# A change to a kernel

A Trainium2 kernel in raw Bass. Each change is traced through the code before it is run; then its result is given, and at the end why.

## The inputs

From the reference program:

~~~python
D_MODEL = 1024
BATCH = 1
SEQ = 256
DEPTH = 2
DEC_BATCH = 8
DEC_SEQ = 8
PAST_LEN = 2048
PAGE_SIZE = 128
D_MIX = 2 * D_MODEL
HG_WIDTH = D_MIX // 2
HG_KDIM = 128
HG_HEADS = HG_WIDTH // HG_KDIM
HG_VDIM = HG_WIDTH // HG_HEADS
HG_CHUNK = 32
LB_FLOOR = 1e-30
M_DINNER = D_MIX - HG_WIDTH
M_HEADDIM = 64
M_HEADS = M_DINNER // M_HEADDIM
M_DSTATE = 128
M_GROUPS = 2
CONV_W = 4
CONV_DIM = M_DINNER + 2 * M_GROUPS * M_DSTATE
M_CHUNK = 64
DT_MIN = 0.001
DT_MAX = 0.1
D_FF = 2816
EPS = 1e-6
PROJ_SIZES = (HG_HEADS * HG_KDIM, HG_HEADS * HG_KDIM, HG_HEADS * HG_VDIM, HG_HEADS * HG_VDIM, M_DINNER, CONV_DIM, M_HEADS)
D_PROJ = sum(PROJ_SIZES)
PROJ_SPLITS = tuple(int(s) for s in np.cumsum(PROJ_SIZES)[:-1])
kernel_name = "hymba_hgrn2_mamba2_macaron_step"
_drawn_inputs = setup_inputs
def setup_inputs(seed: int = 0) -> dict:
    key = jax.random.key(seed)
    ks = jax.random.split(key, 24)
    f32 = jnp.float32
    def nrm(k, shape, fan):
        return jax.random.normal(k, shape, f32) * (fan ** -0.5)
    def gauss(k, shape, s=1.0):
        return jax.random.normal(k, shape, f32) * s
    dt = jnp.exp(jax.random.uniform(ks[9], (DEPTH, M_HEADS), f32) * (math.log(DT_MAX) - math.log(DT_MIN)) + math.log(DT_MIN))
    return {
        "x_prompt": gauss(ks[0], (BATCH, SEQ, D_MODEL)),
        "x_sample": gauss(ks[1], (DEC_BATCH, DEC_SEQ, D_MODEL)),
        "state_hgrn": gauss(ks[2], (DEPTH, DEC_BATCH, HG_HEADS, HG_KDIM, HG_VDIM), 0.5),
        "state_ssm": gauss(ks[3], (DEPTH, DEC_BATCH, M_HEADS, M_HEADDIM, M_DSTATE), 0.5),
        "state_conv": gauss(ks[4], (DEPTH, DEC_BATCH, CONV_W - 1, CONV_DIM)),
        "w_in": nrm(ks[5], (DEPTH, D_MODEL, D_PROJ), D_MODEL),
        "hg_lb_logits": gauss(ks[6], (DEPTH, HG_HEADS * HG_KDIM)),
        "conv_w": nrm(ks[7], (DEPTH, CONV_W, CONV_DIM), CONV_W),
        "conv_b": gauss(ks[8], (DEPTH, CONV_DIM), 0.02),
        "dt_bias": dt + jnp.log(-jnp.expm1(-dt)),
        "a_log": jnp.log(jax.random.uniform(ks[10], (DEPTH, M_HEADS), f32, minval=1.0, maxval=16.0)),
        "d_skip": 1.0 + gauss(ks[11], (DEPTH, M_HEADS), 0.1),
        "hg_norm_w": 1.0 + gauss(ks[12], (DEPTH, HG_WIDTH), 0.05),
        "ssm_norm_w": 1.0 + gauss(ks[13], (DEPTH, M_DINNER), 0.05),
        "w_out": nrm(ks[14], (DEPTH, D_MIX, D_MODEL), D_MIX),
        "ffn1_w_gate": nrm(ks[15], (DEPTH, D_MODEL, D_FF), D_MODEL),
        "ffn1_w_up": nrm(ks[16], (DEPTH, D_MODEL, D_FF), D_MODEL),
        "ffn1_w_down": nrm(ks[17], (DEPTH, D_FF, D_MODEL), D_FF),
        "ffn2_w_gate": nrm(ks[18], (DEPTH, D_MODEL, D_FF), D_MODEL),
        "ffn2_w_up": nrm(ks[19], (DEPTH, D_MODEL, D_FF), D_MODEL),
        "ffn2_w_down": nrm(ks[20], (DEPTH, D_FF, D_MODEL), D_FF),
        "norm_gain": 1.0 + gauss(ks[21], (DEPTH, 6, D_MODEL), 0.05),
    }
def setup_inputs(seed=0):
    import zlib
    import numpy as np
    out = dict(_drawn_inputs(seed))
    spreads = {}
    factors = {}
    for name, (base, spread) in spreads.items():
        noise = np.random.default_rng([zlib.crc32(name.encode()), seed]).standard_normal(out[name].shape)
        drawn = base * np.exp(spread * noise) if base else spread * noise
        out[name] = __import__('jax').numpy.asarray(drawn.astype(out[name].dtype))
    for name, factor in factors.items():
        out[name] = (out[name] * factor).astype(out[name].dtype)
    return out
~~~

## The kernel

This version passes the check below. Parts that the changes do not touch are left out, as marked.

~~~python
from contextlib import ExitStack
import concourse.bass as bass
from concourse import mybir
F32 = mybir.dt.float32
F32R = mybir.dt.float32r
I32 = mybir.dt.int32
U8 = mybir.dt.uint8
ACT = mybir.ActivationFunctionType
ALU = mybir.AluOpType
ds = bass.ds
P = 128
LAYERS = 2
D = 1024
DT_ = D // P
SEQ = 256
NB, SL = 8, 8
NS = NB * SL
T = SEQ + NS
FF = 2816
FT = FF // P
KD = 128
HH_ = 8
HG = 4
MH, HD = 16, 64
PAIRS = MH // 2
CT = 12
# ... lines 27 to 29 left out
XBW = PADP + NB * PADS
# ... lines 31 to 39 left out
U_IN = U_DOWN1 + FT // 2
U_OUT = U_IN + 26
U_UP2 = U_OUT + 8
U_DOWN2 = U_UP2 + FT
UNITS = U_DOWN2 + FT // 2
LEVELS = (1, 2, 4, 8, 16, 32, 64)
SLOT_HEADS = (2, 1, 1)
# ... lines 47 to 53 left out
TILES = ((0, 128), (128, 128), (256, 64))
TURNS = (0, 2, 1)
# ... lines 56 to 60 left out
    def __init__(self, ctx, nc, name, per_layer, before=0):
        self.sem = ctx.enter_context(nc.semaphore(name))
        self.per_layer, self.before = per_layer, before
    def after(self, l, n):
        return l * self.per_layer + (n + self.before)
# ... lines 66 to 68 left out
def build(nc, a, o, ctx):
    base = (nc.sbuf_base + 31) // 32 * 32
    top = nc.sbuf_usable_end
    def place(name, shape, dtype, at):
        size = 4 if dtype in (F32, F32R, I32) else 1
        n = size
        for s in shape[1:]:
            n *= s
        assert at + n <= top, (name, at + n, top)
        return nc.alloc_sbuf_tensor_at(name, shape, dtype, offset=at), (at + n + 31) // 32 * 32
# ... lines 79 to 84 left out
    at_hh = at
# ... lines 86 to 108 left out
    DTR, _ = place("DTR", [MH, T], F32, at_cumt)
# ... lines 110 to 137 left out
    YROW, _ = place("YROW", [P, 3, D], F32, at_sg)
# ... lines 139 to 142 left out
    PRE1, _ = place("PRE1", [P, HG, T], F32, at_hh + 8 * T * 4)
    KF1, _ = place("KF1", [P, HG, T], F32, at_hh + 12 * T * 4)
    QF1, _ = place("QF1", [P, HG, T], F32, at_hl + 8 * T * 4)
    VF1, _ = place("VF1", [P, HG, T], F32, at_hl + 12 * T * 4)
    GO1, _ = place("GO1", [P, HG, T], F32, at_hl + 4 * T * 4)
# ... lines 148 to 150 left out
    SQO, _ = place("SQO", [P, HG, T], F32, at_w)
    FS, _ = place("FS", [P, HG, T], F32, at_w)
    RTO, _ = place("RTO", [P, T], F32, at_w + HG * T * 4)
    QM, _ = place("QM", [P, 2, HG, P], F32, e)
    VF0, e = place("VF0", [P, HG, T], F32, e)
    PROJ = ((PRE0, KF0, QF0, VF0, GO0), (PRE1, KF1, QF1, VF1, GO1))
# ... lines 157 to 164 left out
    tail = 16 * T * 4
# ... lines 166 to 173 left out
    ACC0, _ = place("ACC0", [P, 4, XBW], F32, at_acc)
    ACC1, ea = place("ACC1", [P, 4, XBW], F32, at_apr)
    ACC2, ea = place("ACC2", [P, 4, XBW], F32, ea)
    assert ea <= at_ktok
# ... lines 178 to 180 left out
    XC, e = place("XC", [P, CT, T], F32, e)
    Z, _ = place("Z", [P, PAIRS, T], F32, at_hl + 8 * T * 4)
    at_dtx = e
    DTX, e = place("DTX", [P, 3, MH * HD], F32, e)
    BTOK, ebt = place("BTOK", [P, 3, 2 * P], F32, e)
    GM, em = place("GM", [P, 3, 2, P], F32, at_hh + tail + NB * KD * 4)
    assert em <= at_hl
    CROW, ec = place("CROW", [NB * 3 * 4, CT * P // 4], F32, at_hh + tail + (NB + HG) * KD * 4)
    assert ec <= at_hl
    CS, _ = place("CS", [P, CT, 27], F32, at_ktok)
    SIN2, e6 = place("SIN2", [P, NB, KD], F32, at_acc)
    WXB, e6 = place("WXB", [P, MH * HD], F32, e6)
    assert e6 <= at_acc + 2 * 4 * XBW * 4
# ... lines 194 to 200 stand in the diff
    ST, _ = place("ST", [P, 2, 2, 2, P], F32, ebt)
    STS, e7 = place("STS", [NS, 2, 2, NS], F32, e6)
    DEC, e7 = place("DEC", [P, 2, NB], F32, e7)
    ECX, e7 = place("ECX", [P, 2, MH], F32, e7)
    assert e7 <= at_acc + 2 * 4 * XBW * 4
    YX, e4 = place("YX", [P, 2, 2, HD], F32, at_xh)
# ... lines 207 to 214 stand in the diff
    def gain(l, i, k):
        return PALL[:, l, C_GAIN + 8 * i + k:C_GAIN + 8 * i + k + 1]
    def col(c):
        return PAR[:, c:c + 1]
    def sig(name, per_layer=0, before=0):
        return Signal(ctx, nc, name, per_layer, before)
# ... lines 221 to 233 left out
    unit_done = sig("unit_done", UNITS, 2)
# ... lines 235 to 273 left out
    hs_stored = tuple(sig(f"hs_stored{s}", 2 * 16 * n, 16) for s, n in enumerate(SLOT_HEADS))
# ... lines 275 to 301 left out
    rem_ready = sig("rem_ready", 3)
# ... lines 303 to 308 left out
    z_ready = sig("z_ready", 4)
    acc_ready = sig("acc_ready", CT)
    tap_ready = sig("tap_ready", 3 * CT)
    xc_ready = sig("xc_ready", 6)
    cs_ready = sig("cs_ready", 2)
    csturn_ready = sig("csturn_ready", 1)
    co_ready = sig("co_ready", 1)
    co_stored = sig("co_stored", 32)
# ... lines 317 to 323 stand in the diff
    ht1p_ready = sig("ht1p_ready", 1)
    ht1_ready = sig("ht1_ready", 1)
    span_ready = sig("span_ready", 2 * PAIRS)
    seg_ready = sig("seg_ready", PAIRS)
    e_ready = sig("e_ready", 4 * PAIRS)
    st_ready = sig("st_ready", 2 * PAIRS)
    ms_in = tuple(sig(f"ms_in{s}", 16 * n) for s, n in enumerate((3, 3, 2)))
    ms_stored = tuple(sig(f"ms_stored{s}", 16 * n, 16) for s, n in enumerate((3, 3, 2)))
# ... lines 332 to 334 left out
    cm_ready = sig("cm_ready", 3)
# ... lines 336 to 358 left out
    def unit(u0, i=None, step=2):
        if i is None:
            return u0 % 2, u0, u0 // 2
        return u0 % 2, i * step + u0, i * (step // 2) + u0 // 2
    @block.sync
    def _(sp):
        sp.dma_start(XROW[:, 0:2, :], a["x_prompt"][0].rearrange("(n p) d -> p n d", p=P)).then_inc(x_rows_in.sem, 16)
        sp.dma_start(XROW[0:NS, 2, :], a["x_sample"].rearrange("b t d -> (b t) d")).then_inc(x_rows_in.sem, 16)
        def fetch_columns(l, w, u, c0):
            slot, n, _ = u
# ... lines 369 to 371 left out
        def fetch_rows(l, w, u, r0):
            slot, n, _ = u
            sp.wait_ge(lo_ready.sem, lo_ready.after(l, n) + (1 - 2))
            src = w[ds(l, 1), ds(r0, 256), :].rearrange("o (k p) c -> p (o k) c", p=P)
            sp.dma_start(RAW[:, slot, :].rearrange("p (k c) -> p k c", c=D), src).then_inc(raw_landed[slot].sem, 16)
# ... lines 377 to 396 left out
        for l in range(LAYERS):
            ffn(l, U_UP1, U_DOWN1, "ffn1_w_gate", "ffn1_w_up", "ffn1_w_down")
            for g in range(2):
                for c, c0 in enumerate((COL_F, COL_Q, COL_V, COL_GO)):
                    for s in range(2):
                        fetch_columns(l, a["w_in"], unit(U_IN + 2 * c + s, g, 8), g * 512 + (c0 + 256 * s))
            for first, n, c0 in ((U_IN + 16, 3, COL_X), (U_IN + 22, 2, COL_Z)):
                for i in range(n):
                    for s in range(2):
                        fetch_columns(l, a["w_in"], unit(first + s, i), i * 512 + (c0 + 256 * s))
            for s in hs_stored:
                sp.wait_ge(s.sem, s.after(l, s.per_layer))
            ssm_state_in(l, 0)
            ssm_state_in(l, 1)
            for i in range(2):
                fetch_rows(l, a["w_out"], unit(U_OUT, i), i * 512)
                fetch_rows(l, a["w_out"], unit(U_OUT + 1, i), i * 512 + 256)
            sp.wait_ge(xc_ready.sem, xc_ready.after(l, 2))
            ssm_state_in(l, 2)
            for i in range(PAIRS):
                ssm_states_out(l, i)
                if i + 3 < PAIRS:
                    ssm_state_in(l, i + 3)
            for i in range(2):
                fetch_rows(l, a["w_out"], unit(U_OUT + 4, i), i * 512 + 1024)
                fetch_rows(l, a["w_out"], unit(U_OUT + 5, i), i * 512 + 1280)
            ffn(l, U_UP2, U_DOWN2, "ffn2_w_gate", "ffn2_w_up", "ffn2_w_down")
        for c in range(4):
            d = slice(2 * P * c, 2 * P * c + 2 * P)
            sp.wait_ge(yout_ready.sem, 2 * c + 2)
            sp.dma_start(o["y_prompt"][0, :, d].rearrange("(n p) d -> p n d", p=P), YROW[:, 0:2, d]).then_inc(y_stored.sem, 16)
            sp.dma_start(o["y_sample"].rearrange("b t d -> (b t) d")[:, d], YROW[0:NS, 2, d]).then_inc(y_stored.sem, 16)
        sp.wait_ge(y_stored.sem, 128)
    @block.gpsimd
    def _(pool):
        nc.gpsimd.iota(IT[:], pattern=[[1, P]], base=0, channel_multiplier=0).then_inc(iota_done.sem, 1)
        nc.gpsimd.iota(IS[:], pattern=[[0, P]], base=0, channel_multiplier=1).then_inc(iota_done.sem, 1)
        nc.gpsimd.iota(IBK[:], pattern=[[-SL, NB]], base=0, channel_multiplier=1).then_inc(iota_done.sem, 1)
        def blocked(src, n):
            return (src.rearrange("p (o v) -> p o v", o=1).broadcast_to([NS, NB // 2, n]),
                    BLK4[:].rearrange("p (b o) -> p b o", o=1).broadcast_to([NS, NB // 2, n]))
        def parted_queries(l, g):
# ... lines 439 to 441 left out
            for r in range(2):
                c = slice(SL * r, SL * r + SL)
                nc.gpsimd.tensor_copy(
                    QM[:, r].rearrange("p h (j c) -> p h j c", c=32)[:, :, :, c],
                    W[:, 0, :, SEQ:T].rearrange("p h (j c) -> p h j c", c=2 * SL)[:, :, :, c]).then_inc(qm_ready.sem, 1)
        def hgrn(l, g):
            if g == 0:
                pool.wait_ge(unit_done.sem, unit_done.after(l, U_IN + 1))
# ... lines 450 to 456 left out
            for h in range(HG):
# ... lines 458 to 470 left out
                nc.gpsimd.tensor_tensor(
                    s[:], s[:],
                    PROJ[g][0][:, h, SEQ + SL - 1:T:SL].rearrange("p (b o) -> p b o", o=1).broadcast_to([P, NB, KD]),
                    ALU.mult).then_inc(decayed.sem, 1)
        def blocked_keys(g):
            nc.gpsimd.tensor_tensor(
                BMK[:], BTOK[0:NS, 2, g * P:(g + 1) * P].rearrange("p (o v) -> p o v", o=1).broadcast_to([NS, NB // 2, P]),
                BLK4[:].rearrange("p (b o) -> p b o", o=1).broadcast_to([NS, NB // 2, P]), ALU.mult).then_inc(bmk_ready.sem, 1)
        def mamba(l):
            pool.wait_ge(xb_ready.sem, xb_ready.after(l, 12))
            pool.wait_ge(upd_ready.sem, upd_ready.after(l, 8))
            nc.gpsimd.tensor_tensor(CS[:, :, 0:3], XB[:, :, SEQ:PADP],
                                    ONES[:, 0:1].rearrange("p (a b) -> p a b", a=1).broadcast_to([P, CT, 3]),
                                    ALU.mult).then_inc(cs_ready.sem, 1)
# ... lines 485 to 492 stand in the diff
                nc.gpsimd.tensor_tensor(
                    WX[0:tn, n, :].rearrange("p (h d) -> p h d", d=HD),
# ... lines 495 to 512 stand in the diff
                s = SIN[i % 3]
                nc.gpsimd.tensor_tensor(
                    s[:], s[:],
                    DEC[:, i % 2].rearrange("p (b o) -> p b o", o=1).broadcast_to([P, NB, P]),
                    ALU.mult).then_inc(sdecayed.sem, 1)
                if i == 3:
                    pool.wait_ge(supd_ready.sem, supd_ready.after(l, 4))
                    blocked_keys(1)
# ... lines 521 to 537 left out
    def _(act):
        def copy(out, in_, scale=1.0):
            return nc.scalar.activation(out, in_, ACT.Copy, scale=scale)
        def split_hi(l, u):
            slot, n, k = u
            act.wait_ge(raw_landed[slot].sem, raw_landed[slot].after(l, k * 16 + 16))
            act.wait_ge(unit_done.sem, unit_done.after(l, n) + (1 - 2))
            copy(WH[:, slot, :], RAW[:, slot, :]).then_inc(hi_ready.sem, 1)
        def ahead(u):
            return u[0], u[1] + 2, u[2] + 1
# ... lines 548 to 560 left out
        for s in (s2_stored, *hs_stored, *ms_stored, *sp_stored):
            copy(FREE[:], EPST[:]).then_inc(s.sem, 16)
            act.wait_ge(s.sem, 16)
        for n in (0, 2):
            t0, tn = TILES[n]
# ... lines 566 to 580 left out
        def pre_norm(l, i):
# ... lines 582 to 591 left out
            if i == 1:
                for c in range(4):
                    act.wait_ge(xn_ready.sem, xn_ready.after(l, 2 * c + 2))
                    copy(XH[:, 2 * c:2 * c + 2], XN[:, 2 * c:2 * c + 2]).then_inc(xh_ready.sem, 1)
        def post_norm(l, i, last_unit):
            nc.scalar.preload_act_table_set("natural_log_exp_and_others")
            for m in range(DT_):
                if m < DT_ - 1:
                    act.wait_ge(bank_done.sem, bank_done.after(l, 7 * i + m + 1))
                else:
                    act.wait_ge(unit_done.sem, unit_done.after(l, last_unit + 1))
# ... lines 603 to 608 left out
        def ffn(l, f, up, down):
            def pair(j, par, gate, up_):
                act.wait_ge(unit_done.sem, unit_done.after(l, gate[1]) + 1)
                split_hi(l, ahead(gate))
                act.wait_ge(gr_ready.sem, gr_ready.after(l, j) + 1)
                nc.scalar.activation(SG[:, par], SG[:, par], ACT.Silu).then_inc(sg_ready.sem, 1)
                split_hi(l, ahead(up_))
                act.wait_ge(h_ready.sem, h_ready.after(l, j) + 1)
                copy(HH[:, ds(j * 2 - 22 * f, 2), :], HF[:, par]).then_inc(hh_ready.sem, 1)
# ... lines 618 to 620 left out
            act.wait_ge(unit_done.sem, unit_done.after(l, up + 20) + 1)
            split_hi(l, unit(up + 22))
            act.wait_ge(gr_ready.sem, gr_ready.after(l, 11 * f + 11))
            nc.scalar.activation(SG[:, 0], SG[:, 0], ACT.Silu).then_inc(sg_ready.sem, 1)
            split_hi(l, unit(up + 23))
            act.wait_ge(h_ready.sem, h_ready.after(l, 11 * f + 11))
            copy(HH[:, 20:22, :], HF[:, 0]).then_inc(hh_ready.sem, 1)
# ... lines 628 to 635 left out
        def hgrn_state_in(l, g, h):
            s = h % 3
            act.wait_ge(hs_stored[s].sem, hs_stored[s].after(l, 16 * (g * SLOT_HEADS[s] + h // 3)))
# ... lines 639 to 641 left out
        def projected(l, g, c):
            u = unit(U_IN + 8 * g + c)
            act.wait_ge(unit_done.sem, unit_done.after(l, u[1]) + 1)
# ... lines 645 to 657 left out
            elif c < 4:
                copy(qf[:, h], ps, QSCALE).then_inc(q_ready.sem, 1)
            elif c < 6:
                copy(vf[:, h], ps).then_inc(v_ready.sem, 1)
            else:
                nc.scalar.activation(go[:, h], ps, ACT.Silu).then_inc(go_ready.sem, 1)
        def conv_input(l, j):
            u = unit(U_IN + 16 + j)
            act.wait_ge(unit_done.sem, unit_done.after(l, u[1]) + 1)
# ... lines 667 to 669 left out
            copy(XB[:, 2 * j:2 * j + 2, CW - 1:PADP], PS[:, 6:8, 0:SEQ]).then_inc(xb_ready.sem, 1)
            copy(XB[:, 2 * j:2 * j + 2, PADP:].rearrange("p c (b j) -> p c b j", j=PADS)[:, :, :, CW - 1:],
                 PS[:, 6:8, SEQ:T].rearrange("p c (b j) -> p c b j", j=SL)).then_inc(xb_ready.sem, 1)
        def values(l, g):
            for j, n in enumerate(TURNS):
                tn = TILES[n][1]
                act.wait_ge(vturn_ready.sem, vturn_ready.after(l, g * 3 + j + 1))
                copy(VTOK[0:tn, n, :], PS[0:tn, 4 + j % 2, :]).then_inc(vtok_ready.sem, 1)
        def newest_tap(l, q):
# ... lines 679 to 682 left out
            for c in range(4):
                k = 4 * q + c
                nc.scalar.activation(ACC[q][:, c, 0:CVW], XB[:, k, CW - 1:XBW], ACT.Identity, bias=col(C_CB + k),
                                     scale=col(C_CW + 3 * CT + k)).then_inc(acc_ready.sem, 1)
        def conv_silu(l, q):
            act.wait_ge(tap_ready.sem, tap_ready.after(l, 12 * q + 12))
            nc.scalar.activation(XC[:, 4 * q:4 * q + 4, 0:SEQ], ACC[q][:, :, 0:SEQ], ACT.Silu).then_inc(xc_ready.sem, 1)
            nc.scalar.activation(
                XC[:, 4 * q:4 * q + 4, SEQ:].rearrange("p c (b j) -> p c b j", j=SL),
                ACC[q][:, :, PADP:].rearrange("p c (b j) -> p c b j", j=PADS)[:, :, :, 0:SL], ACT.Silu).then_inc(xc_ready.sem, 1)
        def gate(l, j):
            u = unit(U_IN + 22 + j)
            act.wait_ge(unit_done.sem, unit_done.after(l, u[1]) + 1)
            split_hi(l, ahead(u))
            b = 4 if j == 1 else 6
            nc.scalar.activation(Z[:, 2 * j:2 * j + 2, :], PS[:, b:b + 2, 0:T], ACT.Silu).then_inc(z_ready.sem, 1)
        def hgrn(l, g):
# ... lines 700 to 710 left out
            if g == 1:
                act.wait_ge(cturn_ready.sem, cturn_ready.after(l, 1))
                for c in range(3):
                    copy(XB[:, c::3, PADP:].rearrange("p q (b j) -> p q b j", j=PADS)[:, :, :, 0:CW - 1],
                         PS[:, 5, c * 96:(c + 1) * 96].rearrange("p (b j q) -> p q b j", b=NB, q=4)).then_inc(pads_ready.sem, 1)
            for j, n in enumerate(TURNS):
                tn = TILES[n][1]
                act.wait_ge(kturn_ready.sem, kturn_ready.after(l, g * 3 + j + 1))
                copy(KTOK[0:tn, n, :], PS[0:tn, j, :]).then_inc(ktok_ready.sem, 1)
# ... lines 720 to 722 left out
            copy(S1[:], PS[:, 4, :].rearrange("p (h v) -> p h v", v=KD)).then_inc(s1_ready.sem, 1)
# ... lines 724 to 726 left out
            for h in range(HG):
# ... lines 728 to 735 left out
                act.dma_start(o["hgrn_sample"][ds(l, 1), :, ds(g * 4 + h, 1)].rearrange("o b h k v -> k (o b h) v"),
                              HSIN[g][h % 3][:]).then_inc(hs_stored[h % 3].sem, 16)
# ... lines 738 to 748 left out
            if g == 1:
                act.wait_ge(hs_stored[2].sem, hs_stored[2].after(l, 16))
            copy(HH[:, 4 * g:4 * g + 4, :], SQO[:]).then_inc(ohh_ready.sem, 1)
# ... lines 752 to 764 left out
        def mamba(l):
            act.wait_ge(ohl_ready.sem, ohl_ready.after(l, 2))
            conv_silu(l, 0)
            gate(l, 1)
            act.wait_ge(remp_ready.sem, remp_ready.after(l, 1))
            for k, (r, n) in enumerate(ROWS):
                nc.scalar.activation(REM[r, n], PS[r, 1, 0:48].rearrange("p (n h) -> p n h", h=MH)[:, n], ACT.Exp).then_inc(rem_ready.sem, 1)
            nc.scalar.activation(REM[:, 3], PS[:, 1, 48:64], ACT.Exp).then_inc(rem_ready.sem, 1)
            nc.scalar.activation(ECX[:], PS[:, 1, 80:144].rearrange("p (n c) -> p n c", c=32)[:, :, 0:MH], ACT.Exp).then_inc(ecx_ready.sem, 1)
            for r in (slice(0, MH), slice(32, 32 + MH)):
                copy(CUMT[r, :], PS[r, 0, 0:T]).then_inc(cum_ready.sem, 1)
            for r, n in ROWS:
                copy(CUMS[r, n], PS[r, 1, 64:112].rearrange("p (n h) -> p n h", h=MH)[:, n]).then_inc(cum_ready.sem, 1)
            conv_silu(l, 1)
            gate(l, 2)
            act.wait_ge(xc_ready.sem, xc_ready.after(l, 4))
            conv_silu(l, 2)
            act.wait_ge(hs_stored[2].sem, hs_stored[2].after(l, 32))
            act.wait_ge(csturn_ready.sem, csturn_ready.after(l, 1))
            copy(CO[:].rearrange("p (b c) -> p b c", b=3), PS[0:27, 0:3, :]).then_inc(co_ready.sem, 1)
# ... lines 785 to 791 stand in the diff
                                     ).then_inc(e_ready.sem, 1)
                act.wait_ge(span_ready.sem, span_ready.after(l, 2 * i + 2))
                nc.scalar.activation(STS[:, i % 2].rearrange("p h t -> p (h t)"), STS[:, i % 2].rearrange("p h t -> p (h t)"), ACT.Exp
                                     ).then_inc(e_ready.sem, 1)
                if i > 1:
                    act.wait_ge(sdecayed.sem, sdecayed.after(l, i - 1))
# ... lines 798 to 810 stand in the diff
                if i:
                    act.wait_ge(yx_raw.sem, yx_raw.after(l, i))
                copy(HTS[:].rearrange("p (c b) n -> p c (b n)", c=2), PS[:, 6:8, :]).then_inc(hts_ready.sem, 1)
                act.wait_ge(yx_raw.sem, yx_raw.after(l, i + 1))
                if i:
                    act.wait_ge(y_ready.sem, y_ready.after(l, i))
                for s in range(2):
                    for h in range(2):
                        c = P * s + HD * h
                        copy(YX[:, s, h], PS[:, 1, c:c + HD], ECX[:, s, 2 * i + h:2 * i + h + 1]).then_inc(yx_ready.sem, 1)
                act.wait_ge(sp_stored[i % 2].sem, sp_stored[i % 2].after(l, i // 2 * 16))
# ... lines 822 to 827 stand in the diff
                nc.scalar.activation(SQS[:, 4 * g:4 * g + 4], Z[:, 4 * g:4 * g + 4], ACT.Square).then_inc(sqs_ready.sem, 1)
            split_hi(l, unit(U_OUT + 2))
            split_hi(l, unit(U_OUT + 3))
            act.wait_ge(sstat_ready.sem, sstat_ready.after(l, 1))
# ... lines 832 to 837 left out
            for c in range(4):
                act.wait_ge(ysn_ready.sem, ysn_ready.after(l, 2 * c + 2))
                copy(HH[:, 8 + 2 * c:10 + 2 * c, :], Z[:, 2 * c:2 * c + 2]).then_inc(yh_ready.sem, 1)
# ... lines 841 to 843 left out
            with act.Fori(0, 2) as i:
                split_hi(l, unit(U_OUT + 4, i))
                split_hi(l, unit(U_OUT + 5, i))
# ... lines 847 to 866 left out
        for c in range(4):
            d = slice(2 * P * c, 2 * P * c + 2 * P)
            act.wait_ge(yout_turned.sem, c + 1)
            copy(YROW[:, 0:2, d], PS[:, 2 * c, :].rearrange("p (n d) -> p n d", n=2)).then_inc(yout_ready.sem, 1)
            copy(YROW[0:NS, 2, d], PS[0:NS, 2 * c + 1, 0:2 * P]).then_inc(yout_ready.sem, 1)
    @block.vector
    def _(dve):
        V = nc.vector
        def split_lo(l, u):
            slot, n, _ = u
            dve.wait_ge(hi_ready.sem, hi_ready.after(l, n) + 1)
            V.tensor_tensor(WL[:, slot, :], RAW[:, slot, :], WH[:, slot, :].bitcast(F32), ALU.subtract).then_inc(lo_ready.sem, 1)
        def ahead(u):
            return u[0], u[1] + 2, u[2] + 1
# ... lines 881 to 899 left out
        V.scalar_tensor_tensor(TRI8[:], FIX[0:NS, 0:NS], 8.0, TRI[0:NS, 0:NS], ALU.is_lt, ALU.mult).then_inc(const_step.sem, 1)
        V.scalar_tensor_tensor(USTR8[:], FIX[0:NS, 0:NS], 8.0, USTR[0:NS, 0:NS], ALU.is_lt, ALU.mult).then_inc(const_step.sem, 1)
# ... lines 902 to 904 left out
        V.tensor_copy(TRI8P[:].rearrange("p (j c) -> p j c", c=32)[:, :, 0:2 * SL],
                      TRI8[:].rearrange("p (j c) -> p j c", c=2 * SL)).then_inc(tri8p_step.sem, 1)
# ... lines 907 to 912 left out
        V.tensor_scalar(FB[:, 1], IBK[:], float(SL), None, ALU.is_ge).then_inc(const_step.sem, 1)
# ... lines 914 to 919 left out
        t0, tn = TILES[1]
# ... lines 921 to 1007 left out
        def ffn(l, f, up, down):
            def pair(j, par, hl, gate, up_):
                dve.wait_ge(rinv_ready.sem, rinv_ready.after(l, 4 * f + 1))
                dve.wait_ge(unit_done.sem, unit_done.after(l, gate[1]) + 1)
# ... lines 1012 to 1016 left out
                dve.wait_ge(unit_done.sem, unit_done.after(l, up_[1]) + 1)
# ... lines 1018 to 1050 left out
        def decays(l, g):
            pre, kf = PROJ[g][0:2]
            dve.wait_ge(fsig_ready.sem, fsig_ready.after(l, g * 4 + 2))
            for h in range(HG):
                w = [col(g * 4 + (b + h)) for b in (C_OML, C_LBF)]
                V.tensor_scalar(pre[:, h], pre[:, h], w[0], w[1], ALU.mult, ALU.add).then_inc(fk_ready.sem, 1)
                V.tensor_scalar(kf[:, h], kf[:, h], w[0], None, ALU.mult).then_inc(fk_ready.sem, 1)
        def older_tap(l, q, j):
            for c in range(4):
# ... lines 1060 to 1065 left out
                V.scalar_tensor_tensor(acc, XB[:, k, j:j + CVW], col(C_CW + CT * j + k), acc, ALU.mult, ALU.add).then_inc(tap_ready.sem, 1)
# ... lines 1067 to 1074 left out
        def hgrn(l, g):
            PRE, KF, QF, _, GO = PROJ[g]
# ... lines 1077 to 1082 left out
            for i, m in enumerate(LEVELS, 1):
                w1, w2 = halves(W[:, i % 2], m)
                k1, _ = halves(KF[:], m)
                _, q2 = halves(QF[:], m)
                s1, _ = halves(SUF[:], m)
# ... lines 1088 to 1174 left out
        def spans(l, i):
# ... lines 1176 to 1180 left out
            for n, (t0, tn) in enumerate(TILES):
                for h in range(2):
                    q = V.tensor_scalar(ST[:, i % 2, n, h] if n < 2 else STS[:, i % 2, h], PS[0:tn, 4 + h, t0:t0 + tn],
                                        CUMS[0:tn, n, 2 * i + h:2 * i + h + 1], 0.0, ALU.subtract, ALU.min)
                if n:
                    q.then_inc(span_ready.sem, 1)
        def mamba(l):
            for q in (1, 2):
                for j in range(3):
# ... lines 1190 to 1196 stand in the diff
                b = 3 if j == 1 else 0
                V.tensor_tensor(DTX[0:tn, n, :].rearrange("p (h d) -> p h d", d=HD),
# ... lines 1199 to 1207 stand in the diff
                g = i // 4
                dve.wait_ge(e_ready.sem, e_ready.after(l, 4 * i + 1))
                s = ST[:, i % 2]
                V.tensor_tensor(s, s, GM[:, 0:2, g:g + 1, :].broadcast_to([P, 2, 2, P]), ALU.mult).then_inc(st_ready.sem, 1)
                dve.wait_ge(e_ready.sem, e_ready.after(l, 4 * i + 2))
                s = STS[:, i % 2]
                V.tensor_tensor(s, s, GM[0:NS, 2, g:g + 1, 0:NS].broadcast_to([NS, 2, NS]), ALU.mult).then_inc(st_ready.sem, 1)
            weigh(0)
            for i in range(PAIRS):
                if i + 1 < PAIRS:
                    spans(l, i + 1)
                dve.wait_ge(sdecayed.sem, sdecayed.after(l, i + 1))
                dve.wait_ge(supd_ready.sem, supd_ready.after(l, i + 1))
                s = SIN[i % 3][:].rearrange("p (c b) n -> p c (b n)", c=2)
# ... lines 1222 to 1227 stand in the diff
            dve.wait_ge(ydone.sem, ydone.after(l, PAIRS))
            for g in range(2):
                V.tensor_tensor(Z[:, 4 * g:4 * g + 4], XC[:, 4 * g:4 * g + 4], Z[:, 4 * g:4 * g + 4], ALU.mult).then_inc(yz_ready.sem, 1)
            for g in range(2):
# ... lines 1232 to 1237 left out
            split_lo(l, unit(U_OUT + 2))
            split_lo(l, unit(U_OUT + 3))
            dve.wait_ge(srinv_ready.sem, srinv_ready.after(l, 1))
            for k in range(PAIRS):
                V.scalar_tensor_tensor(Z[:, k], Z[:, k], col(C_SSN + k), SQS[:, k // 4], ALU.mult, ALU.mult).then_inc(ysn_ready.sem, 1)
            for c in range(4):
                dve.wait_ge(yh_ready.sem, yh_ready.after(l, c + 1))
                V.tensor_tensor(HL[:, 8 + 2 * c:10 + 2 * c, :], Z[:, 2 * c:2 * c + 2], HH[:, 8 + 2 * c:10 + 2 * c, :].bitcast(F32),
# ... lines 1246 to 1280 left out
    def _(pe):
        pe.wait_ge(consts_done.sem, 1)
        pe.wait_ge(x_rows_in.sem, 32)
        for n, (t0, tn) in enumerate(TILES):
# ... lines 1285 to 1295 left out
        for _ in range(2):
            pe.matmul(PS[:, 5, 0:8], ONES[:], ONES[:, 0:8], start=True, stop=True).then_inc(unit_done.sem, 1)
# ... lines 1298 to 1302 left out
        def by_columns(l, u, banks, hi=XH, lo=XL):
            slot, n, _ = u
            pe.wait_ge(lo_ready.sem, lo_ready.after(l, n) + 1)
            for s, b in enumerate(banks):
                for k in range(DT_):
                    q = dense(PS[:, b, 0:T], slot, k * 256 + s * P, hi[:, k], lo[:, k], k == 0, k == DT_ - 1)
            q.then_inc(unit_done.sem, 1)
        def by_arrival(l, u, banks, i):
            slot, n, _ = u
# ... lines 1312 to 1323 left out
            q.then_inc(unit_done.sem, 1)
        def half_unit(l, u, bank, s):
            slot, n, _ = u
            pe.wait_ge(lo_ready.sem, lo_ready.after(l, n) + 1)
            for k in range(DT_):
                q = dense(PS[:, bank, 0:T], slot, k * 256 + s * P, XH[:, k], XL[:, k], k == 0, k == DT_ - 1)
            if s:
                q.then_inc(unit_done.sem, 1)
        def by_rows(l, u, k, first=False):
            slot, n, _ = u
# ... lines 1334 to 1339 left out
            q.then_inc(unit_done.sem, 1)
        def by_rows_last(l, u, k):
            slot, n, _ = u
            pe.wait_ge(lo_ready.sem, lo_ready.after(l, n) + 1)
            for m in range(DT_):
                for kk in range(2):
                    q = dense(PS[:, m, 0:T], slot, kk * D + m * P, HH[:, k + kk, :], HL[:, k + kk, :], False, kk == 1)
                q.then_inc((bank_done if m < DT_ - 1 else unit_done).sem, 1)
# ... lines 1348 to 1385 left out
        def turn(src, n, bank, sem):
            t0, tn = TILES[n]
# ... lines 1388 to 1518 left out
        def mamba(l):
# ... lines 1520 to 1528 left out
            for n, (t0, tn) in enumerate(TILES):
                tri = TRI if n < 2 else TRI8
                pe.matmul(PS[0:tn, 1, (4 + n) * MH:(5 + n) * MH], tri[:], AT[0:tn, n, :], start=True, stop=True)
                for r in range(2):
                    q = pe.matmul(PS[32 * r:32 * r + MH, 0, t0:t0 + tn], AT[0:tn, n, :], tri[:], start=True, stop=True)
            q = pe.matmul(PS[:, 1, 7 * MH:8 * MH], TRI8P[:], AT[0:NS, 2, :], start=True, stop=True)
            q.then_inc(remp_ready.sem, 1)
            def running_sums(i):
                if i:
                    pe.wait_ge(span_ready.sem, span_ready.after(l, 2 * i))
                    pe.wait_ge(e_ready.sem, e_ready.after(l, 4 * i))
                for h in range(2):
                    r = slice(32 * h, 32 * h + MH)
# ... lines 1542 to 1544 left out
            pe.wait_ge(z_ready.sem, z_ready.after(l, 1))
            by_columns(l, unit(U_IN + 24), (6, 7))
            pe.wait_ge(cum_ready.sem, cum_ready.after(l, 4))
            pe.wait_ge(cs_ready.sem, cs_ready.after(l, 2))
            for c in range(CT):
                q = pe.transpose(PS[0:27, c // 4, (c % 4) * P:(c % 4 + 1) * P], CS[:, c, :], IDENT[:])
            q.then_inc(csturn_ready.sem, 1)
# ... lines 1552 to 1588 stand in the diff
                pe.wait_ge(ms_in[i % 3].sem, ms_in[i % 3].after(l, (i // 3 + 1) * 16))
                if i:
                    pe.wait_ge(hts_ready.sem, hts_ready.after(l, i))
                for b in range(NB):
# ... lines 1593 to 1597 left out
                for b in range(2):
                    r = slice(32 * b, 32 * b + 32)
                    q = pe.matmul(PS[:, 2 + b, :], WX[r, 2, cc], BMK[r].rearrange("p b n -> p (b n)"), start=True, stop=True)
# ... lines 1601 to 1603 left out
                else:
                    pe.wait_ge(ht1_ready.sem, ht1_ready.after(l, 1))
                    pe.wait_ge(wx_ready.sem, wx_ready.after(l, 4))
# ... lines 1607 to 1612 left out
                if i == 0:
                    pe.wait_ge(cm_ready.sem, cm_ready.after(l, 3))
# ... lines 1615 to 1685 left out
~~~

## The check

Each version is built for the chip and then run in the instruction-level simulator with its race detector on. The run must end, and the outputs must be finite and agree with the reference within bounds. A version can fail by a data race, a semaphore race, a deadlock, NaN or inf, wrong values, a read of memory that it has not written, or a refusal by the build. The simulator fills memory that was never written with NaN and refuses most reads of bytes that still belong to an earlier tile.

## Change 1, to the kernel above

~~~diff
--- before.py
+++ after.py
@@ -194,7 +194,10 @@
     SIN = (SIN0, SIN1, SIN2)
     HSIN2 = [place(f"HSIN2{g}", [P, NB, KD], F32, at_hh + (4, 12)[g] * T * 4)[0] for g in range(2)]
     HSIN = [(SIN0, SIN1, s) for s in HSIN2]
-    CO, _ = place("CO", [27, CT * P], F32, at_hh + 8 * T * 4)
+    CO, eco = place("CO", [27, CT * P], F32, at_hh + 8 * T * 4)
+    CM, eco = place("CM", [P, 2, 2, P], F32, eco)
+    BMK, eco = place("BMK", [NS, NB // 2, P], F32, eco)
+    assert eco <= at_hh + tail
     WX, e3 = place("WX", [P, 3, MH * HD], F32, at_xb)
     HT1, e3 = place("HT1", [P, MH * HD], F32, e3)
     assert e3 <= at_xb + CT * XBW * 4
@@ -207,8 +210,6 @@
     SP, e4 = place("SP", [P, 2, P], F32, e4)
     assert e4 <= at_xl
     HTS, e5 = place("HTS", [P, NB, P], F32, at_xl)
-    BMK, e5 = place("BMK", [NS, NB // 2, P], F32, e5)
-    CM, e5 = place("CM", [P, 2, 2, P], F32, e5)
     assert e5 <= at_hh
     SQS, _ = place("SQS", [P, PAIRS, T], F32, at_xb)
     PS = ctx.enter_context(nc.psum_tensor("PS", [P, 8, 512], F32))
@@ -317,7 +318,7 @@
     xturn_ready = sig("xturn_ready", 3)
     dtx_ready = sig("dtx_ready", 3)
     btok_ready = sig("btok_ready", 3)
-    g_ready = sig("g_ready", 3)
+    g_ready = sig("g_ready", 2)
     gm_ready = sig("gm_ready", 3)
     wx_ready = sig("wx_ready", 4)
     bmk_ready = sig("bmk_ready", 2)
@@ -485,8 +486,16 @@
             nc.gpsimd.tensor_copy(
                 CS[:, :, 3:27].rearrange("p c (b j) -> p c b j", j=3),
                 XB[:, :, PADP:].rearrange("p c (b j) -> p c b j", j=PADS)[:, :, :, SL:]).then_inc(cs_ready.sem, 1)
+            pool.wait_ge(hs_stored[2].sem, hs_stored[2].after(l, 32))
+            nc.gpsimd.memset(CM[:], 0.0).then_inc(cm_ready.sem, 1)
+            pool.wait_ge(cm_ready.sem, cm_ready.after(l, 1))
             pool.wait_ge(rem_ready.sem, rem_ready.after(l, 3))
             pool.wait_ge(xc_ready.sem, xc_ready.after(l, 6))
+            for r in range(2):
+                c = slice(SL * r, SL * r + SL)
+                nc.gpsimd.tensor_copy(
+                    CM[:, :, r].rearrange("p g (j c) -> p g j c", c=32)[:, :, :, c],
+                    XC[:, 10:12, SEQ:T].rearrange("p g (j c) -> p g j c", c=2 * SL)[:, :, :, c]).then_inc(cm_ready.sem, 1)
             for j, n in enumerate(TURNS):
                 tn = TILES[n][1]
                 pool.wait_ge(dtx_ready.sem, dtx_ready.after(l, j + 1))
@@ -495,18 +504,12 @@
                     DTX[0:tn, n, :].rearrange("p (h d) -> p h d", d=HD),
                     REM[0:tn, n, :].rearrange("p (h o) -> p h o", o=1).broadcast_to([tn, MH, HD]),
                     ALU.mult).then_inc(wx_ready.sem, 1)
+                if j == 1:
+                    pool.wait_ge(btok_ready.sem, btok_ready.after(l, 2))
+                    blocked_keys(0)
             nc.gpsimd.tensor_tensor(
                 WXB[:].rearrange("p (h d) -> p h d", d=HD), DTX[:, 0, :].rearrange("p (h d) -> p h d", d=HD),
                 REM[:, 3, :].rearrange("p (h o) -> p h o", o=1).broadcast_to([P, MH, HD]), ALU.mult).then_inc(wx_ready.sem, 1)
-            nc.gpsimd.memset(CM[:], 0.0).then_inc(cm_ready.sem, 1)
-            pool.wait_ge(cm_ready.sem, cm_ready.after(l, 1))
-            for r in range(2):
-                c = slice(SL * r, SL * r + SL)
-                nc.gpsimd.tensor_copy(
-                    CM[:, :, r].rearrange("p g (j c) -> p g j c", c=32)[:, :, :, c],
-                    XC[:, 10:12, SEQ:T].rearrange("p g (j c) -> p g j c", c=2 * SL)[:, :, :, c]).then_inc(cm_ready.sem, 1)
-            pool.wait_ge(btok_ready.sem, btok_ready.after(l, 3))
-            blocked_keys(0)
             for i in range(PAIRS):
                 pool.wait_ge(hts_turned.sem, hts_turned.after(l, i + 1))
                 pool.wait_ge(e_ready.sem, e_ready.after(l, 4 * i + 4))
@@ -785,7 +788,6 @@
             act.wait_ge(co_ready.sem, co_ready.after(l, 1))
             act.dma_start(o["conv_prompt"][ds(l, 1), 0].rearrange("o j c -> (o j) c"), CO[0:3, :]).then_inc(co_stored.sem, 16)
             act.dma_start(o["conv_sample"][ds(l, 1)].rearrange("o b j c -> (o b j) c"), CO[3:27, :]).then_inc(co_stored.sem, 16)
-            gate(l, 3)
             def decays(i):
                 act.wait_ge(span_ready.sem, span_ready.after(l, 2 * i + 1))
                 nc.scalar.activation(ST[:, i % 2].rearrange("p n h t -> p (n h t)"), ST[:, i % 2].rearrange("p n h t -> p (n h t)"), ACT.Exp
@@ -798,13 +800,22 @@
                 for h in range(2):
                     r = slice(HD * h, HD * h + HD)
                     nc.scalar.activation(DEC[r, i % 2], PS[r, 4 + h, SEQ + SL - 1:T:SL], ACT.Exp).then_inc(e_ready.sem, 1)
-            decays(0)
-            for j, n in enumerate(TURNS):
+            def tokens(j):
+                n = TURNS[j]
                 tn = TILES[n][1]
                 act.wait_ge(xturn_ready.sem, xturn_ready.after(l, j + 1))
                 copy(BTOK[0:tn, n, :], PS[0:tn, 5 if j == 1 else 2, 0:2 * P]).then_inc(btok_ready.sem, 1)
+            decays(0)
+            tokens(0)
+            nc.scalar.preload_act_table_set("silu_and_others")
+            last_gate = unit(U_IN + 25)
+            act.wait_ge(unit_done.sem, unit_done.after(l, last_gate[1]) + 1)
+            nc.scalar.activation(Z[:, 6:8, :], PS[:, 6:8, 0:T], ACT.Silu).then_inc(z_ready.sem, 1)
+            tokens(1)
+            tokens(2)
             act.wait_ge(ht1p_ready.sem, ht1p_ready.after(l, 1))
-            copy(HT1[:].rearrange("p (g c) -> p g c", g=2), PS[:, 0:2, :]).then_inc(ht1_ready.sem, 1)
+            copy(HT1[:].rearrange("p (g c) -> p g c", g=2), PS[:, 4:6, :]).then_inc(ht1_ready.sem, 1)
+            nc.scalar.preload_act_table_set("exp_and_others")
             act.wait_ge(ecx_ready.sem, ecx_ready.after(l, 1))
             for i in range(PAIRS):
                 act.wait_ge(hts_turned.sem, hts_turned.after(l, i + 1))
@@ -822,6 +833,8 @@
                 copy(SP[:, i % 2], PS[:, 1, 2 * P:3 * P]).then_inc(spn_ready.sem, 1)
                 if i + 1 < PAIRS:
                     decays(i + 1)
+                if i == 1:
+                    split_hi(l, ahead(last_gate))
             nc.scalar.preload_act_table_set("natural_log_exp_and_others")
             for g in range(2):
                 act.wait_ge(yz_ready.sem, yz_ready.after(l, g + 1))
@@ -1190,7 +1203,6 @@
                     older_tap(l, q, j)
                 split_lo(l, ahead(unit(U_IN + 22 + q)))
             spans(l, 0)
-            split_lo(l, ahead(unit(U_IN + 25)))
             for j, n in enumerate(TURNS):
                 tn = TILES[n][1]
                 dve.wait_ge(xturn_ready.sem, xturn_ready.after(l, j + 1))
@@ -1199,9 +1211,12 @@
                                 PS[0:tn, b:b + 2, :].rearrange("p b (h d) -> p (b h) d", d=HD),
                                 DTT[0:tn, n, :].rearrange("p (h o) -> p h o", o=1).broadcast_to([tn, MH, HD]),
                                 ALU.mult).then_inc(dtx_ready.sem, 1)
-                dve.wait_ge(g_ready.sem, g_ready.after(l, j + 1))
+            for j, n in enumerate(TURNS):
+                tn = TILES[n][1]
+                dve.wait_ge(g_ready.sem, g_ready.after(l, 2 if j == 2 else 1))
                 tri = TRI if n < 2 else TRI8
-                V.tensor_tensor(GM[0:tn, n, :, 0:tn], PS[0:tn, 6 + j % 2, 0:2 * P].rearrange("p (g t) -> p g t", g=2)[:, :, 0:tn],
+                b, c = ((6, 0), (6, 2 * P), (7, 0))[j]
+                V.tensor_tensor(GM[0:tn, n, :, 0:tn], PS[0:tn, b, c:c + 2 * P].rearrange("p (g t) -> p g t", g=2)[:, :, 0:tn],
                                 tri[:].rearrange("p (o t) -> p o t", o=1).broadcast_to([tn, 2, tn]), ALU.mult).then_inc(gm_ready.sem, 1)
             dve.wait_ge(gm_ready.sem, gm_ready.after(l, 3))
             def weigh(i):
@@ -1222,6 +1237,8 @@
                 V.tensor_tensor(s, s, PS[:, 2:4, :], ALU.add).then_inc(ssm_new.sem, 1)
                 if i + 1 < PAIRS:
                     weigh(i + 1)
+                if i == 3:
+                    split_lo(l, ahead(unit(U_IN + 25)))
                 dve.wait_ge(y_ready.sem, y_ready.after(l, i + 1))
                 V.scalar_tensor_tensor(XC[:, i], XC[:, i], col(C_DSK + i), PS[:, 0, 0:T], ALU.mult, ALU.add).then_inc(ydone.sem, 1)
             dve.wait_ge(z_ready.sem, z_ready.after(l, 4))
@@ -1552,37 +1569,42 @@
             pe.wait_ge(z_ready.sem, z_ready.after(l, 2))
             running_sums(0)
             pe.wait_ge(z_ready.sem, z_ready.after(l, 3))
-            by_columns(l, unit(U_IN + 25), (6, 7))
-            pe.wait_ge(co_ready.sem, co_ready.after(l, 1))
-            pe.wait_ge(xc_ready.sem, xc_ready.after(l, 6))
-            pe.wait_ge(z_ready.sem, z_ready.after(l, 4))
-            pe.wait_ge(rem_ready.sem, rem_ready.after(l, 3))
-            for j, n in enumerate(TURNS):
-                t0, tn = TILES[n]
+            def turned(j):
+                t0, tn = TILES[TURNS[j]]
                 b, bb = (3, 5) if j == 1 else (0, 2)
-                if j == 1:
-                    pe.wait_ge(span_ready.sem, span_ready.after(l, 2))
-                    pe.wait_ge(e_ready.sem, e_ready.after(l, 4))
-                if j == 2:
-                    pe.wait_ge(dtx_ready.sem, dtx_ready.after(l, 1))
-                    pe.wait_ge(btok_ready.sem, btok_ready.after(l, 1))
-                    pe.wait_ge(gm_ready.sem, gm_ready.after(l, 1))
                 for k in range(10):
                     c = (k % 4) * P
                     q = pe.transpose(PS[0:tn, (b + k // 4) if k < 8 else bb, c:c + P], XC[:, k, t0:t0 + tn], IDENT[:])
                 q.then_inc(xturn_ready.sem, 1)
+            half_unit(l, unit(U_IN + 25), 6, 0)
+            pe.wait_ge(co_ready.sem, co_ready.after(l, 1))
+            pe.wait_ge(xc_ready.sem, xc_ready.after(l, 6))
+            turned(0)
+            half_unit(l, unit(U_IN + 25), 7, 1)
+            pe.wait_ge(span_ready.sem, span_ready.after(l, 2))
+            pe.wait_ge(e_ready.sem, e_ready.after(l, 4))
+            turned(1)
+            pe.wait_ge(dtx_ready.sem, dtx_ready.after(l, 1))
+            pe.wait_ge(btok_ready.sem, btok_ready.after(l, 1))
+            turned(2)
+            pe.wait_ge(z_ready.sem, z_ready.after(l, 4))
+            for j, n in enumerate(TURNS):
+                t0, tn = TILES[n]
+                b, c = ((6, 0), (6, 2 * P), (7, 0))[j]
                 for g in range(2):
-                    q = pe.matmul(PS[0:tn, 6 + j % 2, g * P:g * P + tn], XC[:, 8 + g, t0:t0 + tn], XC[:, 10 + g, t0:t0 + tn],
+                    q = pe.matmul(PS[0:tn, b, c + g * P:c + g * P + tn], XC[:, 8 + g, t0:t0 + tn], XC[:, 10 + g, t0:t0 + tn],
                                   start=True, stop=True)
-                q.then_inc(g_ready.sem, 1)
+                if j:
+                    q.then_inc(g_ready.sem, 1)
             pe.wait_ge(wx_ready.sem, wx_ready.after(l, 1))
-            pe.wait_ge(dtx_ready.sem, dtx_ready.after(l, 3))
+            pe.wait_ge(dtx_ready.sem, dtx_ready.after(l, 2))
+            pe.wait_ge(btok_ready.sem, btok_ready.after(l, 2))
             for g in range(2):
-                q = pe.matmul(PS[:, g, :], BTOK[:, 0, g * P:(g + 1) * P], WX[:, 0, g * 512:(g + 1) * 512], start=True, stop=True)
+                q = pe.matmul(PS[:, 4 + g, :], BTOK[:, 0, g * P:(g + 1) * P], WX[:, 0, g * 512:(g + 1) * 512], start=True, stop=True)
             q.then_inc(ht1p_ready.sem, 1)
             pe.wait_ge(gm_ready.sem, gm_ready.after(l, 3))
             pe.wait_ge(btok_ready.sem, btok_ready.after(l, 3))
-            pe.wait_ge(wx_ready.sem, wx_ready.after(l, 3))
+            pe.wait_ge(dtx_ready.sem, dtx_ready.after(l, 3))
             for i in range(PAIRS):
                 g = i // 4
                 cc = slice(i * P, (i + 1) * P)
~~~

### Trace

1. The diff in order, no judgement.
   - Layout: `CO` at `at_hh + 8 * T * 4`, then `CM` and `BMK` chained behind it, out of the `at_xl` region.
   - `g_ready` goes from 3 to 2 per layer.
   - Pool: the `CM` memset and copies move to the front, behind `hs_stored[2]`. `blocked_keys(0)` moves after the second WX turn, behind `btok_ready` 2.
   - Act: `gate(l, 3)` is removed. `tokens(j)` and the last Silu are interleaved, HT1 is copied from banks 4:6, and `split_hi(l, ahead(last_gate))` goes in the pair loop at `i == 1`.
   - Vector: `split_lo(l, ahead(unit(U_IN + 25)))` moves from before the DTX turns to pair `i == 3`. The GM loop is split off and reads banks 6, 6, 7.
   - PE: unit U_IN+25 is split by `half_unit` around `turned(0)`. `turned` is separate, the G matmuls use banks 6, 6, 7, HT1P uses banks 4 and 5, and waits are changed.
   - The sync engine's program has no hunk.

2. Layout. With T = 320, CO starts at offset 10240 from `at_hh` and takes 12*128*4 = 6144 bytes, up to 16384. CM takes 2048, up to 18432, and BMK takes 2048, up to 20480. `tail` = 16*320*4 = 20480, so `assert eco <= at_hh + tail` holds with equality.

3. Who else owns 16384..20480? KF1 covers 15360..20480 and `HSIN2[1]` covers 15360..19456. The last use of `HSIN2[1]` is the store that increments `hs_stored[2]`. Pool waits for `after(l, 32)`, the full two stores of the layer, before the memset. KF1 bytes 19456..20480 are first overwritten by `blocked_keys(0)`, after `btok_ready` 2. That follows `xturn_ready`, which PE issues in program order after all of its hgrn work. Later, HH slots 8..15 are written by Act after `ysn_ready`, which follows `ydone` 8 and `supd_ready` 8, so the BMK readers are finished. This closes.

4. `cm_ready`: memset gives 1 and two copies give 2, making 3 per layer, which matches `sig("cm_ready", 3)`. The copies read XC[10:12] after `xc_ready` 6. Closed.

5. `g_ready`: PE increments at j=1 and j=2, total 2. Vector waits for 1, 1, 2. The j=0 and j=1 matmuls both land in bank 6 before increment 1, and PE then writes bank 7 while Vector reads bank 6. Each matmul is a lone start/stop group, so clearing the bits of bank 6 leaves the earlier data intact, as the Trainium skill's PSUM page states. Closed.

6. Banks 0 to 2 for `turned(0)`: is the dropped `rem_ready` wait missed? PE waited for `cum_ready` 4 earlier. Act's REM and ECX exps precede the CUM copies on its FIFO, and the PSUM page calls the ScalarE queue strict FIFO. `co_ready` covers the CS transposes. `turned(1)` in banks 3, 4, 5 waits for span 2 and `e_ready` 4. `turned(2)` waits for dtx 1 and btok 1, the readers of banks 0, 1 and 2. Closed.

7. HT1P in banks 4 and 5: bank 4 is read by the DTX of turn 1 (dtx 2) and bank 5 by `tokens(1)` (btok 2), and both are waited for. Act reads `PS[:, 4:6, :]` after `ht1p_ready`. The next writer of banks 4 and 5 is `running_sums(1)`, and its call site is left out. Whether `ht1_ready` precedes it cannot be settled from the printed lines.

8. WX tile 2 for the first update matmul: the wait for wx 3 is gone. Pool writes WX turn 1 before `blocked_keys(0)`, each core does its share in that order, and both instructions span 64 partitions. A `bmk_ready` wait would therefore cover it. That wait sits in left-out lines.

9. Bank 6/7 order around the last gate: `half_unit` 6 comes after `z_ready` 3. `half_unit` 7 increments `unit_done`, Act's Silu gives `z_ready` 4, and PE waits for it before the G matmuls. `half_unit` needs the lo part of U_IN+25, which Vector makes at q = 1 (`ahead(unit(U_IN + 23))`). The start has no cycle: Act's `tokens(0)` needs only `xturn_ready` 1, given before the second half.

10. The moved split. `ahead(unit(U_IN + 25))` is n = U_IN+27 = U_OUT+1. The lo increments in order are then U_IN+25 (q=1), U_OUT+0 (q=2), and U_OUT+1 only inside pair `i == 3`. Who needs the lo of U_OUT+1 before that? PE's own use of that unit is not the only one: the sync engine refills RAW slots behind lo splits.

11. The sync program, unchanged, runs in this order: `ssm_state_in(l, 0)`, `ssm_state_in(l, 1)`, then `for i in range(2): fetch_rows(... unit(U_OUT, i) ...)` and `fetch_rows(... unit(U_OUT + 1, i) ...)`, then `xc_ready` 2, then `ssm_state_in(l, 2)`. Each fetch does `sp.wait_ge(lo_ready.sem, lo_ready.after(l, n) + (1 - 2))`.
    - n = U_OUT: needs the lo of U_OUT-2 = U_IN+24. Available.
    - n = U_OUT+1: needs the lo of U_IN+25. Available.
    - n = U_OUT+2: needs the lo of U_OUT. Available after q = 2.
    - n = U_OUT+3: waits for `after(l, U_OUT+3) - 1`, which equals `after(l, U_OUT+1) + 1`, the value a PE consumer waits for on unit U_OUT+1. It therefore needs the lo of U_OUT+1, whatever `before` is.
    Before the change that split preceded the DTX turns. Now the sync engine stops here until Vector reaches pair 3.

12. Can Vector reach pair 3 with the sync engine stopped? State 2 has not been issued, because `ssm_state_in(l, 2)` stands behind the blocked fetch.
    - PE pair 0: `ms_in[0]`, issued. Pair 1: `ms_in[1]`, issued.
    - PE pair 2: `pe.wait_ge(ms_in[2].sem, ms_in[2].after(l, 16))`. Slot 2 is first filled by `ssm_state_in(l, 2)`, so PE stops.
    - Pool pair 2 waits for `hts_turned` 3, which PE does not give, so `sdecayed` stays at 2.
    - Vector pair 2: `dve.wait_ge(sdecayed.sem, sdecayed.after(l, 3))` stops. The `if i == 3:` split is never reached.
    The cycle is: sync waits for lo U_OUT+1, Vector waits for `sdecayed` 3, Pool waits for `hts_turned` 3, PE waits for `ms_in[2]`, and that is sync's to issue.

13. Does another path break the cycle? Act's `split_hi` at `i == 1` supplies only the hi part and gives no `lo_ready`. No other printed line issues state 2, and `ssm_states_out(l, 0)` is also behind the same fetch. The waits are plain thresholds, each of an in-order sequencer, so the stop occurs on every schedule, in layer 0.

14. Weighing. The relocated buffers, G banks and counts close. The banks 4/5 reuse for HT1P has an unseen next writer and remains only possible. The slot-refill cycle is certain. The forecast is that the run stops in layer 0's pair loop, with PE waiting for state 2 and the sync engine waiting for the delayed lo split.

Verdict before the run: it deadlocks (chance of passing: 3 in 100).

### Result

The version deadlocked.

~~~text
DeadlockException: Deadlock detected!
simulate(): machine quiescent with 5 timeline(s) still parked — deadlock:
  Core 0: PE waits for SP, SP waits for DVE, DVE waits for PE.
  The program has branches, so an instruction said to be still to come may never run.
  Core 0: PE is stuck at I-7515 (EventSemaphore, just before kernel.py:1615): ms_in2 (Sem216) is 0 and must be >= 16. SP I-294 (DMACopy, kernel.py:388) would add 16, but comes 2 instructions after I-291, where SP is stuck; 3 more instructions would add to it.
  Core 0: SP is stuck at I-291 (DMACopy, kernel.py:377): lo_ready (Sem113) is 62 and must be >= 63. DVE I-3589 (TensorTensor, kernel.py:891) would add 1, but comes 23 instructions after I-3557, where DVE is stuck; 69 more instructions would add to it.
  Core 0: DVE is stuck at I-3557 (EventSemaphore, just before kernel.py:1196): seg_ready (Sem211) is 3 and must be >= 4. PE I-7535 (Matmult, kernel.py:1560) would add 1, but comes 17 instructions after I-7515, where PE is stuck; 12 more instructions would add to it.
  Core 0: PL is stuck at I-786 (EventSemaphore, just before kernel.py:517): hts_turned (Sem220) is 2 and must be >= 3. PE I-7523 (Matmult, kernel.py:1615) would add 1, but comes 8 instructions after I-7515, where PE is stuck; 13 more instructions would add to it.
  Core 0: ACT is stuck at I-1541 (EventSemaphore, just before kernel.py:543): hts_turned (Sem220) is 2 and must be >= 3. PE I-7523 (Matmult, kernel.py:1615) would add 1, but comes 8 instructions after I-7515, where PE is stuck; 13 more instructions would add to it.
~~~

## Trying a fix

Steps 11 and 12 found it: `lo_ready` 62 of 63 stops SP, and `ms_in2` 0 of 16 stops PE. Only DVE's stop differs: `spans(l, 3)` lacks `seg_ready` 4, before `sdecayed` 3. The lo split must precede that wait; pair 1 still delays it behind the turns.

~~~diff
--- before.py
+++ after.py
@@ -1238,5 +1238,5 @@
                 if i + 1 < PAIRS:
                     weigh(i + 1)
-                if i == 3:
+                if i == 1:
                     split_lo(l, ahead(unit(U_IN + 25)))
                 dve.wait_ge(y_ready.sem, y_ready.after(l, i + 1))
~~~

After `weigh(2)` Vector needs only the hi half; Act gives it after the rest of `decays(2)`, whose `sdecayed` 1 Vector has already passed. `lo_ready` reaches 63, so SP can issue state 2. Counts and split order stay the same. Pairs 2 to 7 and the reuse of HH over CM and BMK have not yet run, so a hidden fault remains possible but unlikely. Chance of passing: 82 in 100.

The patched version passed the check.

The pass confirms that the run ends with the lo split in pair 1; that version was not run on a chip. The patch cures the cycle and adds no wait. It gives up two pairs of the intended delay.

"The lo split must precede that wait" holds only while sync's printed order stands: state 2 behind the waiting fetch. The `spans` wait rests on the message, as its line is left out.

## Why change 1 failed

The deciding rule comes from the code: an in-order sequencer cannot pass its wait, and here the missing increment depends on a DMA which that same sequencer issues later. A chip would hang too (not run); the Trainium skill's page on debugging hangs lists unsatisfiable semaphore waits as a cause. Before the change, the early split on Vector supplied the count before any pair.

The trace in hindsight. The forecast was right. Steps 10 and 11 decided it.

Step 12 is false at "Vector pair 2: `dve.wait_ge(sdecayed.sem, sdecayed.after(l, 3))` stops": Vector stops earlier in that trip, in `spans(l, 3)`. Its cycle "Vector waits for `sdecayed` 3" is false likewise: the reported cycle is PE, SP and DVE, and Pool is only held up by it.

Steps 7 and 8 rested on left-out lines. The patched version keeps the HT1P banks and the dropped `wx_ready` 3 wait, so its pass settles both for the simulator only.

To carry over. When an increment is moved later, find each wait that cannot pass without it and list what the waiting engine does after that wait; none of it may be needed, directly or through other engines, to reach the moved increment. For a lo split in this kernel, one such wait stands before the fetch two units further on.
